# A change to a kernel

A Trainium2 kernel in raw Bass for eight cores. Each change is traced through the code before it is run; then its result is given, and at the end why.

## The inputs

From the reference program:

~~~python
D_MODEL = 1024
BATCH = 8
SEQ = 4096
DEPTH = 1
CHUNK = 64
SUB = 16
N_SUB = CHUNK // SUB
HG_DK = 128
HG_HEADS = D_MODEL // HG_DK
HG_DV = D_MODEL // HG_HEADS
HG_WIDTH = HG_HEADS * HG_DK
HG_VWIDTH = HG_HEADS * HG_DV
CONV_WIDTH = D_MODEL
CONV_TAPS = 31
FFN_HIDDEN = -(-8 * D_MODEL // (3 * 256)) * 256
DEEPNORM_ALPHA = (2 * DEPTH) ** 0.25
DEEPNORM_BETA = (8 * DEPTH) ** -0.25
LN_EPS = 1e-5
IN_WIDTH = 2 * HG_WIDTH + 2 * HG_VWIDTH + 2 * CONV_WIDTH + 2 * D_MODEL
IN_SPLITS = [HG_WIDTH,
             2 * HG_WIDTH,
             2 * HG_WIDTH + HG_VWIDTH,
             2 * HG_WIDTH + 2 * HG_VWIDTH,
             2 * HG_WIDTH + 2 * HG_VWIDTH + CONV_WIDTH,
             2 * HG_WIDTH + 2 * HG_VWIDTH + 2 * CONV_WIDTH,
             2 * HG_WIDTH + 2 * HG_VWIDTH + 2 * CONV_WIDTH + D_MODEL]
kernel_name = "hgrn2_conformer_conv_gated_hybrid"
def setup_inputs(seed: int = 0) -> dict:
    key = jax.random.key(seed)
    ks = jax.random.split(key, 20)
    f32 = jnp.float32
    def nrm(k, shape, scale):
        return jax.random.normal(k, shape, f32) * scale
    return {
        "x": jax.random.normal(ks[0], (BATCH, SEQ, D_MODEL), f32),
        "w_in": nrm(ks[1], (DEPTH, D_MODEL, IN_WIDTH), D_MODEL ** -0.5),
        "lb_param": nrm(ks[2], (DEPTH + 1, HG_WIDTH), 0.1),
        "hg_norm_g": 1.0 + nrm(ks[3], (DEPTH, HG_DV), 0.01),
        "w_hg_out": nrm(ks[4], (DEPTH, HG_VWIDTH, D_MODEL), HG_VWIDTH ** -0.5),
        "conv_w": nrm(ks[5], (DEPTH, CONV_TAPS, CONV_WIDTH), CONV_TAPS ** -0.5),
        "conv_b": nrm(ks[6], (DEPTH, CONV_WIDTH), 0.01),
        "conv_ln_g": 1.0 + nrm(ks[7], (DEPTH, CONV_WIDTH), 0.01),
        "conv_ln_b": nrm(ks[8], (DEPTH, CONV_WIDTH), 0.01),
        "w_conv_out": nrm(ks[9], (DEPTH, CONV_WIDTH, D_MODEL), CONV_WIDTH ** -0.5),
        "w_out": nrm(ks[10], (DEPTH, D_MODEL, D_MODEL), D_MODEL ** -0.5 * DEEPNORM_BETA),
        "ln1_g": 1.0 + nrm(ks[11], (DEPTH, D_MODEL), 0.01),
        "ln1_b": nrm(ks[12], (DEPTH, D_MODEL), 0.01),
        "w_ffn_in": nrm(ks[13], (DEPTH, D_MODEL, 2 * FFN_HIDDEN), D_MODEL ** -0.5),
        "w_ffn_out": nrm(ks[14], (DEPTH, FFN_HIDDEN, D_MODEL), FFN_HIDDEN ** -0.5 * DEEPNORM_BETA),
        "ln2_g": 1.0 + nrm(ks[15], (DEPTH, D_MODEL), 0.01),
        "ln2_b": nrm(ks[16], (DEPTH, D_MODEL), 0.01),
    }
~~~

## The kernel

This version passes the check below. Parts that the changes do not touch are left out, as marked.

~~~python
import numpy as np
from contextlib import ExitStack
import concourse.bass as bass
import concourse.mybir as mybir
from concourse.bass_utils import run_bass_kernel_spmd
F32 = mybir.dt.float32
BF16 = mybir.dt.bfloat16
AF = mybir.ActivationFunctionType
ALU = mybir.AluOpType
D = 1024
NH = 8
FFN = 2816
# ... lines 13 to 18 left out
SEQ = 4096
TS = 512
NST = SEQ // TS
NBLK = SEQ // 128
NSTEP = 4 * NST
TW = 158
CG = 16
UW = 33
# ... lines 27 to 34 left out
SLOT1 = {0: 0, 1: 1, 8: 4, 2: 2, 9: 3, 3: 4, 4: 0, 10: 1, 5: 3, 6: 2, 11: 4, 7: 1}
W1NTH = {4: 1, 10: 1, 7: 2, 2: 1, 6: 2, 9: 1, 5: 2, 3: 1, 11: 2}
AT_F, AT_Q, AT_A, AT_O, AT_V, AT_G = range(6)
OFF = 16
HALF_AT = {(28, AT_Q): 0, (28, AT_A): 1, (29, AT_F): 2, (29, AT_G): 3, (30, AT_F): 4, (30, AT_A): 5, (31, AT_F): 6,
# ... lines 40 to 54 stand in the diff
            a = len(units)
            for _ in range(blocks.get(at, 0)):
                assert g % NBLK or g < 2 * NBLK or c >= CG * (g // NBLK - 1)
                units.append(("g", g // NBLK, g % NBLK))
                g += 1
            for _ in range(convs.get(at, 0)):
# ... lines 61 to 63 left out
            behind[-1].append(range(a, len(units)))
    assert (g, c) == (4 * NBLK, 4 * CG)
    return units, behind, glu
def w1_plan(glu):
    free = {9: (0, 0), 2: (0, 0), 3: (0, 1), 10: (1, 0), 4: (1, 0), 5: (0, 2), 11: (2, 0), 6: (2, 0), 7: (0, 3)}
    left = [(b, k) for b in (9, 2, 3, 10, 4, 5, 11, 6, 7) for k in range(4)]
# ... lines 70 to 76 stand in the diff
def merge_order():
    out = [(0, j, 0) for j in range(8)] + [(0, j, 1) for j in range(8)]
    for i in range(1, NST):
# ... lines 80 to 97 left out
def build_nc(S):
# ... lines 99 to 101 left out
        return nc.dram_tensor(name, shape, F32, kind="ExternalInput").ap()
    x_d = din("x", [S, D])
    xt_d = din("xt", [NST, 128, 8, TS])
    xw_d = din("xw", [128, 8, 1024])
    w1_d = din("w1", [NW1, 128, 4096])
# ... lines 107 to 116 left out
    units, behind, glu_before = c_plan()
    w1_pieces = w1_plan(glu_before)
    A = Sbuf(nc)
    es = ExitStack()
    with es:
# ... lines 122 to 126 left out
        mask = A.at("mask", take(512), [128, 128], F32)
        pp = A.at("pp", take(PP_N * 4), [128, PP_N], F32)
        identB = A.at("identB", take(256), [128, 128], BF16)
        ones128 = A.at("ones128", take(256), [128, 128], BF16)
        ones1024 = A.at("ones1024", take(256), [128, 128], BF16)
        lbt = A.at("lbt", take(128), [128, 4, NH], F32)
# ... lines 133 to 142 left out
        slots = [A.at(f"W{i}", wo + i * 8192, [128, 8, 512], BF16) for i in range(5)]
        ro = take(65536)
        xT = A.at("xT", ro, [128, NST, 8, TS], BF16)
        uo = take(2 * 256 * UW * 2)
        ub = [A.at(f"u{i}", uo + i * 256 * UW * 2, [128, 64, UW, 4], BF16) for i in range(2)]
        to = take(2 * 5120)
# ... lines 149 to 152 left out
        stg = [A.at("stg0", ro + 32768, [128, 8, 512], F32), A.at("stg1", ro + 49152, [128, 8, 512], F32),
               A.at("stg2", wo + 2 * 8192, [128, 8, 512], F32),
               A.at("stg3", uo + 256 * UW * 2, [128, 8, 512], F32)]
        stg01 = A.at("stg01", ro + 32768, [128, 8, 1024], F32)
# ... lines 157 to 159 left out
        Qp = A.at("Qp", take(2048), [128, 2, TS], BF16)
        Q2 = A.at("Q2", take(2048), [128, 2, TS], BF16)
        og = [A.at(f"og{p}", take(2048), [128, 2, TS], BF16) for p in range(2)]
        vt = A.at("v", take(2048), [128, 4, 256], BF16)
        ktm = A.at("ktm", take(2048), [128, 2, 4, 128], BF16)
# ... lines 165 to 171 left out
        Eb = [A.at(f"E{p}", take(128), [128, 2, 10], F32) for p in range(2)]
        rb = [A.at(f"r{p}", take(128), [128, 2, 8], F32) for p in range(2)]
# ... lines 174 to 212 left out
        pe_f, pe_q, pe_t, pe_a, pe_k, pe_og, pe_o, pe_v, pe_m = [sem("pe_" + n) for n in "f q t a k og o v m".split()]
        pe_glu, pe_conv = sem("pe_glu"), sem("pe_conv")
        pe_mg, pe_op, pe_f1, pe_f2, pe_ls = [sem("pe_" + n) for n in "mg op f1 f2 ls".split()]
        x0_cast, glu_tanh, y_act = sem("x0_cast"), sem("glu_tanh"), sem("y_act")
        f_tanh, q_silu, o_silu, o_sq, f_ln = [sem(n) for n in "f_tanh q_silu o_silu o_sq f_ln".split()]
        v_copy, ek_exp, en_exp, r_ln, r_exp, lb_tanh = [sem(n) for n in "v_copy ek_exp en_exp r_ln r_exp lb_tanh".split()]
        gate, f1_silu, hb_done, ln2_id = [sem(n) for n in "gate f1_silu hb_done ln2_id".split()]
        cv_sq, cv_mean, cv_lv, cv_rstd, un_done = [sem(n) for n in "cv_sq cv_mean cv_lv cv_rstd un_done".split()]
        ones_set, w8_cast, w0_cast, w1_cast, xt_cast = [sem(n) for n in "ones_set w8_cast w0_cast w1_cast xt_cast".split()]
        prep, mask_done, glu_u, y_dve = [sem(n) for n in "prep mask_done glu_u y_dve".split()]
        kt_copy, am_done, u_up, ot_done, f_scan = [sem(n) for n in "kt_copy am_done u_up ot_done f_scan".split()]
# ... lines 224 to 238 left out
        d_os, d_on, d_xT2, d_pp, d_id, d_tab, d_lnt = [sem("d_" + n) for n in "os on xT2 pp id tab lnt".split()]
# ... lines 240 to 244 left out
        d_stage = list(d_v.values()) + list(d_vs.values()) + d_T + d_ht + d_R
        loads = []
        def plan_loads():
            seq = [0, 4] * 4 + [0, 4, 2, 1] * 2 + [5, 6, 2, 1, 0, 4] * 64
            plain, cast, seen = {}, {}, set()
            def add(b, used, kc=8):
# ... lines 251 to 290 left out
        for n_, o_ in enumerate(loads):
# ... lines 292 to 295 left out
        def flat(a):
            return a.rearrange("p a t -> p (a t)")
        def by64(a):
            return a.rearrange("p (c t) -> p c t", t=64)
        def two(i):
            return pst[:, i * 512:(i + 2) * 512]
        def one(i):
            return pst[:, i * 512:(i + 1) * 512]
        H0, H1, H2 = two(0), two(2), two(4)
        Kf = [K3[:, h].rearrange("p c s t -> p (c s t)") for h in range(2)]
        def u_of(q):
            return 32 * (q + 1)
# ... lines 308 to 314 stand in the diff
            def products(lst):
                for o, l, r, s0, s1 in lst:
                    i = pe.matmul(o, lhsT=l, rhs=r, start=s0, stop=s1)
                return i
            def proj(ps, W, c0, t):
                return products([(ps[:, h * 512:(h + 1) * 512], W[:, kc, c0 + h * 128:c0 + (h + 1) * 128],
# ... lines 321 to 327 stand in the diff
                if b in W1NTH:
# ... lines 329 to 342 stand in the diff
                    x_there(k // 4)
                    products([(ps, xT[:, k // 4, kc, k % 4 * 128:k % 4 * 128 + 128], W[:, kc, :], kc == 0, kc == 7)
                              for kc in range(8)]).then_inc(pe_glu, 1)
                else:
                    e, b0 = divmod(k, NBLK // 2)
                    products([(ps[:, i * 256:(i + 1) * 256], xT[:, b // 4, kc, b % 4 * 128:b % 4 * 128 + 128],
                               W[:, kc, e * 256:(e + 1) * 256], kc == 0, kc == 7)
                              for i, b in ((0, 2 * b0), (1, 2 * b0 + 1)) for kc in range(8)]).then_inc(pe_glu, 1)
            def conv(n, G):
# ... lines 352 to 364 left out
                products(lst).then_inc(pe_conv, 1)
            def run_units(s, at):
                for n in behind[s][at]:
                    if units[n][0] == "g":
                        glu(n, *units[n][1:])
                    else:
                        conv(n, units[n][1])
# ... lines 372 to 417 stand in the diff
                                         Kf[h][:, b * 256:b * 256 + 128], identB[:])
                i.then_inc(pe_t, 1)
                pe.wait_ge(f_tanh, min(s + 1, NSTEP))
                if s == NSTEP:
                    pe.wait_ge(ot_done, NSTEP - 1)
                products([(H0[:, h * 512 + b * 128 + hf * 64:h * 512 + b * 128 + hf * 64 + 64],
                           Kf[h][:, b * 256 + hf * 64:b * 256 + hf * 64 + 128],
                           Qp[:, h, b * 128 + hf * 64:b * 128 + hf * 64 + 64], True, True)
                          for h in range(2) for b in range(4) for hf in range(2)]).then_inc(pe_a, 1)
            def state_terms(s):
                pe.wait_ge(kt_copy, s)
# ... lines 429 to 497 left out
            def merge_23(n):
                if n == 9:
                    pe.wait_ge(v_copy, NSTEP)
# ... lines 501 to 507 left out
            for s in range(1, NSTEP):
                p, t = divmod(s, NST)
# ... lines 510 to 523 stand in the diff
                    pe.wait_ge(cv_shift, 8)
                    pe.wait_ge(cv_sq, 8)
                    pe.wait_ge(gate, 3)
                    pe.wait_ge(branch, 3)
                    for ps, src in ((one(6), un), (one(7), mixed)):
                        products([(ps, ones1024[:], src[:, j, :], j == 0, j == 7) for j in range(8)]).then_inc(pe_ls, 1)
                keys(s)
                run_units(s, AT_A)
# ... lines 532 to 537 stand in the diff
                half_at(s, AT_G)
                outputs(s)
                run_units(s, AT_O)
                v_proj(s)
                run_units(s, AT_V)
# ... lines 543 to 630 left out
        def scalar_program(act):
            def ac(out, in_, func, **kw):
                return act.activation(out=out, in_=in_, func=func, **kw)
            def glu_gate(no, ps, out=None):
                act.wait_ge(pe_glu, no + 1)
                if no > 1:
                    act.wait_ge(glu_u, no - 1)
                ac(sg1[no % 2][:] if out is None else out, ps, AF.Tanh, scale=0.5).then_inc(glu_tanh, 1)
            def run_units(s, at):
                for n in behind[s][at]:
                    ps = one(6 + n % 2)
                    if units[n][0] == "g":
                        no = glu_no[n]
                        if units[n][1] < 3:
                            glu_gate(no, ps[:, 256:512])
                        else:
                            glu_gate(no, ps.rearrange("p (a b) -> p a b", a=2)[:, :, 128:256],
                                     sg1[no % 2][:].rearrange("p (a b) -> p a b", a=2))
                    elif units[n][1] % 2:
                        G = units[n][1]
                        act.wait_ge(pe_conv, G + 1)
                        if G > 2:
                            act.wait_ge(d_y[G % 3], 16 * (G // 3))
                        ac(yst[G % 3][:, :, ::-1], ps.rearrange("p (a b) -> p a b", a=4), AF.Copy, scale=0.5
                           ).then_inc(y_act, 1)
# ... lines 656 to 663 stand in the diff
                    act.wait_ge(k3_done, 2 * s)
                ac(flat(F1[:]), H0, AF.Tanh, scale=0.5).then_inc(f_tanh, 1)
            def query_silu(s):
                act.wait_ge(pe_q, s + 1)
                if s:
                    act.wait_ge(qp_done, 2 * s)
                ac(flat(F0[:]), H1, AF.Silu).then_inc(q_silu, 1)
            def gate_silu(s):
# ... lines 672 to 678 stand in the diff
                    act.wait_ge(pe_m, s - 1)
                ac(flat(osq[:]), H0, AF.Square).then_inc(o_sq, 1)
            def decays(s):
                p = s // NST
                act.wait_ge(f_tanh, s + 1)
                act.wait_ge(prep, 7)
                for h in range(2):
# ... lines 686 to 694 stand in the diff
                    act.wait_ge(f_scan, 2 * s + h + 1)
                    ac(F3[:, h, :], F2[:, h, :], AF.Exp).then_inc(ek_exp, 1)
                for h in range(2):
                    act.wait_ge(ek_exp, 2 * s + h + 1)
                    ac(F2[:, h, :], F2[:, h, :], AF.Exp, scale=-1.0).then_inc(en_exp, 1)
            def out_rstd(s):
                act.wait_ge(pe_m, s)
                if s > 1:
                    act.wait_ge(on_done, s - 1)
                ac(flat(rs1[:]), H2, AF.Ln, bias=c_eps_rms).then_inc(r_ln, 1)
                act.wait_ge(r_ln, s)
                ac(flat(rs1[:]), flat(rs1[:]), AF.Exp, scale=-0.5).then_inc(r_exp, 1)
# ... lines 707 to 731 left out
            def conv_mean(i, ps):
                ac(cmean[:], ps, AF.Copy).then_inc(cv_mean, 1)
            def half_at(s, at):
                if (s, at) in HALF_AT:
                    merge_gate(HALF_AT[s, at], one(6))
                for j in SHIFT_AT.get((s, at), ()):
                    if j == 0:
                        act.wait_ge(pe_v, 24)
# ... lines 740 to 746 stand in the diff
                query_silu(s)
                run_units(s, AT_Q)
                half_at(s, AT_Q)
                if s == 29:
                    act.wait_ge(pe_ls, 1)
                    conv_mean(0, one(6))
                run_units(s, AT_A)
# ... lines 754 to 771 stand in the diff
            merge_gate(9, one(2))
            merge_gate(10, one(6))
            merge_gate(11, one(2))
            out_square(NSTEP)
            out_rstd(NSTEP)
# ... lines 777 to 872 left out
        def vector_program(dve):
            def tt(out, a, b, op):
                return dve.tensor_tensor(out=out, in0=a, in1=b, op=op)
            def ts(out, a, s1, s2, op0, op1):
                return dve.tensor_scalar(out=out, in0=a, scalar1=s1, scalar2=s2, op0=op0, op1=op1)
            def stt(out, a, s, b, op0, op1):
                return dve.scalar_tensor_tensor(out=out, in0=a, scalar=s, in1=b, op0=op0, op1=op1)
# ... lines 880 to 887 stand in the diff
                    stt(u[:, :, 1 + k, :], quad(sg[:]), 1.0, quad(ps[:, 0:256]), ALU.add, ALU.mult).then_inc(glu_u, 1)
                    return
                e, b0 = divmod(k, NBLK // 2)
                for i in range(2):
                    inst = stt(u[:, e * 32:(e + 1) * 32, 1 + 2 * b0 + i, :], quad(sg[:, i * 128:(i + 1) * 128]), 1.0,
                               quad(ps[:, i * 256:i * 256 + 128]), ALU.add, ALU.mult)
                inst.then_inc(glu_u, 1)
            def run_units(s, at):
                for n in behind[s][at]:
                    ps = one(6 + n % 2)
                    if units[n][0] == "g":
                        glu_mul(glu_no[n], *units[n][1:], ps)
                    elif units[n][1] % 2 == 0:
                        G = units[n][1]
                        dve.wait_ge(pe_conv, G + 1)
                        if G > 2:
                            dve.wait_ge(d_y[G % 3], 16 * (G // 3))
                        ts(yst[G % 3][:, :, ::-1], ps.rearrange("p (a b) -> p a b", a=4), 0.5, None, ALU.mult, ALU.bypass
                           ).then_inc(y_dve, 1)
            dve.memset(ones128[:], 1.0 / 128.0).then_inc(ones_set, 1)
            dve.memset(ones1024[:], 1.0 / 1024.0)
            dve.memset(mask[:], 1.0).then_inc(ones_set, 1)
            dve.memset(smask[:], 1.0).then_inc(ones_set, 1)
            dve.memset(ub[0][:, :, 0:1, :], 0.0)
            dve.wait_ge(ones_set, 3)
# ... lines 913 to 937 stand in the diff
            tt(pp[:, 44:46], pp[:, 44:46], pp[:, 46:48], ALU.add).then_inc(prep, 1)
# ... lines 939 to 958 stand in the diff
                tt(Am[:].rearrange("p h a b -> p (h a) b"), H0.rearrange("p (a b) -> p a b", a=8),
                   mask[:].unsqueeze(1).broadcast_to([128, 8, 128]), ALU.mult).then_inc(am_done, 1)
            def state(s):
                tp = (s - 1) % NST
                dve.wait_ge(pe_k, s)
                dve.wait_ge(r_done, s)
                dve.wait_ge(u_zero, 2 * ((s - 1) // NST + 1))
                for b in range(4):
                    for h in range(2):
                        g, n = tp * 4 + b, 8 * (s - 1) + 2 * b + h
                        if n > 1:
                            dve.wait_ge(u_up, n - 1)
                        stt(U[h][:, g % 6, :], U[h][:, (g - 1) % 6, :], rb[(s - 1) % 2][:, h, 2 * b:2 * b + 1],
                            H2[:, h * 512 + b * 128:h * 512 + (b + 1) * 128], ALU.mult, ALU.add).then_inc(u_up, 1)
            def out_gate(s):
                dve.wait_ge(pe_o, s)
                stt(flat(ot[:]), H0, gn, flat(og[(s - 1) % 2][:]), ALU.mult, ALU.mult).then_inc(ot_done, 1)
            def scans(s):
                for h in range(2):
# ... lines 978 to 991 stand in the diff
                        ).then_inc(k3_done, 1)
                dve.wait_ge(e_copy, 3 * s + 2)
                for h in range(2):
# ... lines 995 to 1003 stand in the diff
                dve.wait_ge(ot_done, s)
                if s > 1:
                    dve.wait_ge(d_os, 16 * (s - 1))
                tt(flat(onst[:]), flat(ot[:]), flat(rs1[:]), ALU.mult).then_inc(on_done, 1)
            def merge_branch(n, py):
# ... lines 1009 to 1012 left out
                stt(sa, sa, 1.0, py, ALU.add, ALU.mult).then_inc(branch, 1)
# ... lines 1014 to 1029 left out
            def conv_norm(i, j):
# ... lines 1031 to 1033 left out
                stt(ta[:], cpre[:, j, :], cb[:, j:j + 1], cmean[:], ALU.add, ALU.subtract).then_inc(cv_ta, 1)
                dve.wait_ge(cv_rstd, i + 1)
                dve.wait_ge(cv_ta, 8 * i + j + 1)
                tt(ta[:], ta[:], crstd[:], ALU.mult).then_inc(cv_tb, 1)
            def half_at(s, at):
                if (s, at) in HALF_AT:
                    merge_branch(HALF_AT[s, at], one(7))
                for j in SHIFT_AT.get((s, at), ()):
                    if j == 0:
                        dve.wait_ge(pe_conv, 4 * CG)
# ... lines 1044 to 1050 stand in the diff
                half_at(s, AT_Q)
# ... lines 1052 to 1076 stand in the diff
            merge_branch(10, one(7))
            state(NSTEP)
            merge_branch(11, one(3))
            out_gate(NSTEP)
            def shift_1(j):
                if j == 0:
                    dve.wait_ge(pe_v, NSTEP)
# ... lines 1084 to 1234 left out
            for h in range(2):
                c = slice(h * 512, (h + 1) * 512)
                stt(R[:, 3, c], R[:, 3, c], st[:, 32:33], lnt[:, 2, c], ALU.subtract, ALU.mult).then_inc(ln2_a, 1)
                dve.wait_ge(ln2_a, h + 1)
                stt(R[:, 3, c], R[:, 3, c], st[:, 35:36], lnt[:, 3, c], ALU.mult, ALU.add).then_inc(ln2_b, 1)
# ... lines 1240 to 1248 stand in the diff
                pool.wait_ge(*free[b])
                pool.dma_start(out=slots[i][:, 2 * k:2 * k + 2, :].rearrange("p a b -> p (a b)"),
# ... lines 1251 to 1259 stand in the diff
                E, En, r = Eb[t % 2], Eb[(t + 1) % 2], rb[s % 2]
                pool.wait_ge(ek_exp, 2 * s + 2)
# ... lines 1262 to 1265 left out
                if t == 0:
# ... lines 1267 to 1269 left out
                    pool.memset(E[:, :, 0:1], 1.0).then_inc(u_zero, 1)
# ... lines 1271 to 1279 left out
                tt = pool.tensor_tensor(out=r[:, :, 0:8:2], in0=E[:, :, 0:8:2], in1=E[:, :, 1:8:2], op=ALU.mult)
                tt.then_inc(r_done, 1)
# ... lines 1282 to 1287 left out
            for s in range(NSTEP):
                b0, b1 = [max(0, min(NCAST, (k - 2) * NCAST // 23)) for k in (s, s + 1)]
                pieces = w1_pieces[s]
# ... lines 1291 to 1296 stand in the diff
                if len(pieces) > 1:
                    pool.wait_ge(o_silu, s + 1)
# ... lines 1299 to 1301 left out
                    cast(b, 0)
                ends_of_chunks(s)
# ... lines 1304 to 1311 stand in the diff
                    pool.wait_ge(d_os, 16 * NSTEP)
                    pool.wait_ge(glu_u, u_of(3))
                else:
                    pool.wait_ge(pe_mg, 32 * i)
                pool.dma_start(out=xT2[:], in_=xt_d[i]).then_inc(d_xT2, 16)
            def power(out, st, a, done, ready, n):
                pool.wait_ge(ready, n)
                pool.tensor_tensor(out=out, in0=st[:, a:a + 1], in1=c_mhalf, op=ALU.pow).then_inc(done, 1)
# ... lines 1320 to 1353 left out
            for i in range(1, NST):
# ... lines 1355 to 1359 left out
                if i + 2 < NST:
# ... lines 1361 to 1363 left out
                    for j in range(1, 8):
# ... lines 1365 to 1374 left out
                        pool.tensor_tensor(out=crstd[:], in0=sc[2][:] if j == 1 else crstd[:], in1=sc[2 + j % 2][:],
                                           op=ALU.add).then_inc(cv_s2, 1)
# ... lines 1377 to 1380 left out
        def sync_program(sp):
            def dma(out, in_):
                return sp.dma_start(out=out, in_=in_)
            n = [0]
            def stage(dst, src):
                dma(dst, src).then_inc(d_stage[n[0]], 16)
# ... lines 1387 to 1402 stand in the diff
                dma(Tt[G % 2][:], bass.AP(tabb_d.tensor, G * CG * TW, [[1, 128], [1, CG * TW]])).then_inc(d_T[G % 2], 16)
            def store_y(G):
                sp.wait_ge(*y_copied(G))
                dma(bass.AP(ys_h, G * CG * S, [[128, 128], [4 * S, 4], [1, 128]]), yst[G % 3][:]).then_inc(d_y[G % 3], 16)
            def run_units(s, at):
                for u in behind[s][at]:
                    if units[u][0] == "c":
                        G = units[u][1]
                        if G + 2 < 4 * CG:
                            taps(G + 2)
                        if G:
                            store_y(G - 1)
# ... lines 1415 to 1479 left out
            def hidden(i, tb):
                sp.wait_ge(hb_done, 4 * i + tb + 1)
                if tb == 0:
                    sp.wait_ge(pe_f1, 44 * i)
                    if i == 0:
                        sp.wait_ge(pe_ls, 10)
                sp.dma_start_transpose(out=hT[:, :, tb * 128:(tb + 1) * 128], in_=hb[tb % 2][:]).then_inc(d_ht[tb], 16)
            def store_out(i, tb):
# ... lines 1488 to 1496 stand in the diff
                    for q in range(3):
                        load_conv(0, q)
# ... lines 1499 to 1599 left out
def pack_weights(w_in, w_hg, w_cv, w_out, w_f1, w_f2):
    def blk(cols):
        b = np.concatenate(cols, axis=1)
        kc = b.shape[0] // 128
# ... lines 1604 to 1608 left out
    w1 = []
# ... lines 1610 to 1633 left out
def make_in_maps(x, w_in, lb_param, hg_norm_g, w_hg_out, conv_w, conv_b, conv_ln_g, conv_ln_b,
# ... lines 1635 to 1637 left out
    lnp = np.ascontiguousarray(np.broadcast_to(
        np.concatenate([f(ln1_g)[0], f(ln1_b)[0], f(ln2_g)[0], f(ln2_b)[0]])[None], (128, 4 * D)))
    w1, w2 = pack_weights(f(w_in)[0], f(w_hg_out)[0], f(w_conv_out)[0], f(w_out)[0], f(w_ffn_in)[0], f(w_ffn_out)[0])
    shared = {"w1": w1, "w2": w2, "tab": pack_taps(f(conv_w)[0]), "pp": pp, "lnp": lnp,
# ... lines 1642 to 1648 stand in the diff
def post(out):
    return block_reversed(np.asarray(out, dtype=np.float32))
# ... lines 1651 to 1657 left out
~~~

## The check

Each version is built for the chip and then run in the instruction-level simulator with its race detector on. The run must end, and the outputs must be finite and agree with the reference within bounds. A version can fail by a data race, a semaphore race, a deadlock, NaN or inf, wrong values, a read of memory that it has not written, or a refusal by the build. The simulator fills memory that was never written with NaN and refuses most reads of bytes that still belong to an earlier tile.

## Change 1, to the kernel above

~~~diff
--- before.py
+++ after.py
@@ -40,15 +40,14 @@
            (31, AT_A): 7}
 SHIFT_AT = {(28, AT_F): (0, 1), (28, AT_Q): (2, 3), (28, AT_A): (4, 5), (28, AT_V): (6, 7)}
 NORM_AT = {(30, AT_F): (0,), (30, AT_Q): (1, 2), (30, AT_A): (3,), (31, AT_F): (4,), (31, AT_Q): (5, 6), (31, AT_A): (7,)}
-X_AT = {1: ((3, 0, 4), (3, 1, 5), (4, 0, 7), (4, 1, 9)), 2: ((5, 0, 11), (5, 1, 13)), 3: ((6, 0, 17), (6, 1, 19)),
-        4: ((7, 0, 23), (7, 1, 25))}
+X_AT = {2: ((4, 0, 1), (4, 1, 3), (5, 0, 5), (5, 1, 7)), 3: ((6, 0, 9), (6, 1, 11), (7, 0, 13), (7, 1, 15))}
 def c_plan():
-    units, behind, glu, g, c = [], [], [], 4, 0
+    units, behind, glu, g, c = [], [], [], 0, 0
     for s in range(NSTEP + 1):
         glu.append(g)
-        ng = min(4 * NBLK, 4 + 6 * s if s < 6 else 34 + 5 * (s - 5)) - g
+        ng = max(0, min(4 * NBLK, 8 * (s - 1) if s < 6 else 32 + 16 * (s - 5) // 3)) - g
         nc = max(0, min(4 * CG, 8 * (s - 5) // 3 if s < 18 else 32 + 16 * (s - 17) // 5)) - c
-        blocks = {AT_F: min(ng, 2), AT_Q: min(max(0, ng - 2), ng // 2 - 1), AT_A: min(max(0, ng - 2), (ng - 1) // 2)}
+        blocks = {AT_F: min(ng, 2), AT_Q: max(0, ng - 2) // 2, AT_A: max(0, ng - 1) // 2}
         convs = {AT_O: nc > 0, AT_V: nc > 1, AT_Q: nc > 2, AT_A: nc > 3}
         behind.append([])
         for at in range(5):
@@ -70,7 +69,7 @@
     plan = []
     for s in range(NSTEP + 1):
         plan.append([])
-        for _ in range(2 if s else 0):
+        for _ in range(2 if s > 1 else 0):
             if left and s >= free[left[0][0]][0] * NST and glu[s] >= free[left[0][0]][1] * NBLK:
                 plan[-1].append(left.pop(0))
     return plan
@@ -308,7 +307,7 @@
         glu_no = {}
         for n_, u_ in enumerate(units):
             if u_[0] == "g":
-                glu_no[n_] = 4 + len(glu_no)
+                glu_no[n_] = len(glu_no)
         def y_copied(G):
             return (y_act if G % 2 else y_dve), G // 2 + 1
         def tensor_program(pe):
@@ -321,7 +320,7 @@
                                   xT[:, t, kc, :], kc == 0, kc == 7) for h in range(2) for kc in range(8)])
             def x_there(t):
                 if t in (1, 2):
-                    pe.wait_ge(xt_cast, 2 * t)
+                    pe.wait_ge(xt_cast, 2 * t + 2)
                 elif t > 2:
                     pe.wait_ge(d_x[t], 32)
             def w1_there(b):
@@ -329,14 +328,16 @@
                     pe.wait_ge(d_w1[SLOT1[b]], 64 * W1NTH[b])
             def bank_read(n):
                 if n < 2:
-                    pe.wait_ge(glu_u, n + 1)
+                    pe.wait_ge(o_silu, 1)
                 elif units[n - 2][0] == "g":
                     pe.wait_ge(glu_u, glu_no[n - 2] + 1)
                 else:
                     pe.wait_ge(*y_copied(units[n - 2][1]))
             def glu(n, q, k):
                 W, ps = slots[SLOT1[8 + q]], one(6 + n % 2)
-                if k == 0:
+                if k == 0 and q == 0:
+                    pe.wait_ge(w8_cast, 4)
+                elif k == 0:
                     w1_there(8 + q)
                 bank_read(n)
                 if q < 3:
@@ -372,46 +373,46 @@
             pe.wait_ge(ones_set, 1)
             for _ in range(NWARM):
                 pe.matmul(pst[:, 3584:3712], lhsT=ones128[:], rhs=ones128[:], start=True, stop=True)
-            for kc in range(8):
-                pe.wait_ge(w8_cast, kc + 1)
-                pe.wait_ge(x0_cast, kc + 1)
-                for b in range(4):
-                    i = pe.matmul(one((6, 7, 4, 5)[b]), lhsT=xT[:, 0, kc, b * 128:b * 128 + 128],
-                                  rhs=slots[SLOT1[8]][:, kc, :], start=kc == 0, stop=kc == 7)
-                    if kc == 7:
-                        i.then_inc(pe_glu, 1)
             Wqf, Woi = slots[SLOT1[0]], slots[SLOT1[1]]
-            for kq in range(4):
-                pe.wait_ge(w0_cast, kq + 1)
+            def forget_query(t, kcs):
                 for ps, c0, done in ((H0, 256, pe_f), (H1, 0, pe_q)):
                     i = products([(ps[:, h * 512:(h + 1) * 512], Wqf[:, kc, c0 + h * 128:c0 + (h + 1) * 128],
-                                   xT[:, 0, kc, :], kc == 0, kc == 7) for h in range(2) for kc in (2 * kq, 2 * kq + 1)])
-                    if kq == 3:
+                                   xT[:, t, kc, :], kc == 0, kc == 7) for h in range(2) for kc in kcs])
+                    if kcs[-1] == 7:
                         i.then_inc(done, 1)
-            pe.wait_ge(glu_u, 4)
+            def first_v(tbs, kcs):
+                return products([(H2[:, tb * 256:(tb + 1) * 256], xT[:, 0, kc, tb * 128:(tb + 1) * 128],
+                                  Woi[:, kc, 256:512], kc == 0, kc == 7) for tb in tbs for kc in kcs])
+            for kc in range(8):
+                pe.wait_ge(w0_cast, kc + 1)
+                pe.wait_ge(x0_cast, kc + 1)
+                forget_query(0, (kc,))
+            pe.wait_ge(f_tanh, 1)
+            pe.wait_ge(q_silu, 1)
+            for kq in range(4):
+                pe.wait_ge(xt_cast, kq + 1)
+                forget_query(1, (2 * kq, 2 * kq + 1))
             for kq in range(4):
                 pe.wait_ge(w1_cast, kq + 1)
-                i = products([(H2[:, h * 512:(h + 1) * 512], Woi[:, kc, h * 128:(h + 1) * 128],
-                               xT[:, 0, kc, :], kc == 0, kc == 7) for h in range(2) for kc in (2 * kq, 2 * kq + 1)])
+                kcs = (2 * kq, 2 * kq + 1)
+                i = products([(one(6 + h), Woi[:, kc, h * 128:(h + 1) * 128], xT[:, 0, kc, :], kc == 0, kc == 7)
+                              for h in range(2) for kc in kcs])
+                first_v((0, 2), kcs)
             i.then_inc(pe_og, 1)
+            first_v((1, 3), range(8)).then_inc(pe_v, 1)
             def v_proj(s):
                 p, t = divmod(s, NST)
-                if s:
-                    pe.wait_ge(o_silu, s + 1)
-                else:
-                    pe.wait_ge(q_silu, 1)
+                pe.wait_ge(o_silu, s + 1)
                 products([(H1[:, tb * 256:(tb + 1) * 256], xT[:, t, kc, tb * 128:(tb + 1) * 128],
                            slots[SLOT1[2 * p + 1]][:, kc, 256:512], kc == 0, kc == 7)
                           for tb in range(4) for kc in range(8)]).then_inc(pe_v, 1)
-            v_proj(0)
-            run_units(0, AT_V)
             def keys(s):
-                pv = H2[:, 0:512].bitcast(BF16)
+                pv = (H2 if s > 1 else H1)[:, 0:512].bitcast(BF16)
                 pe.wait_ge(ke_done, 2 * s)
                 if s > 1:
                     pe.wait_ge(r_ln, s - 1)
                 else:
-                    pe.wait_ge(o_silu, 1)
+                    pe.wait_ge(q_silu, 2)
                 for h in range(2):
                     for b in range(4):
                         i = pe.transpose(pv[:, (h * 4 + b) * 128:(h * 4 + b + 1) * 128],
@@ -510,14 +511,15 @@
                 Wqf, Woi = slots[SLOT1[2 * p]], slots[SLOT1[2 * p + 1]]
                 if t == 0:
                     w1_there(2 * p)
-                x_there(t)
                 if s > 1:
+                    x_there(t)
                     pe.wait_ge(ot_done, s - 1)
-                proj(H0, Wqf, 256, t).then_inc(pe_f, 1)
+                    proj(H0, Wqf, 256, t).then_inc(pe_f, 1)
                 run_units(s, AT_F)
                 half_at(s, AT_F)
-                pe.wait_ge(v_copy, s)
-                proj(H1, Wqf, 0, t).then_inc(pe_q, 1)
+                if s > 1:
+                    pe.wait_ge(v_copy, s)
+                    proj(H1, Wqf, 0, t).then_inc(pe_q, 1)
                 run_units(s, AT_Q)
                 half_at(s, AT_Q)
                 if s == 29:
@@ -532,6 +534,8 @@
                 half_at(s, AT_A)
                 state_terms(s)
                 pe.wait_ge(q_silu, s + 1)
+                if s == 1:
+                    pe.wait_ge(kt_copy, 1)
                 if t == 0:
                     w1_there(2 * p + 1)
                 proj(H1, Woi, 0, t).then_inc(pe_og, 1)
@@ -656,8 +660,6 @@
             for kc in range(8):
                 act.wait_ge(d_stage[kc], 16)
                 ac(xT[:, 0, kc, :], stg01[:, kc, 0:512], AF.Copy).then_inc(x0_cast, 1)
-            for b in range(4):
-                glu_gate(b, one((6, 7, 4, 5)[b])[:, 256:512])
             def forget_tanh(s):
                 act.wait_ge(pe_f, s + 1)
                 if s:
@@ -672,7 +674,7 @@
                 act.wait_ge(pe_og, s + 1)
                 if s > 1:
                     act.wait_ge(ot_done, s - 1)
-                ac(flat(og[s % 2][:]), H1 if s else H2, AF.Silu).then_inc(o_silu, 1)
+                ac(flat(og[s % 2][:]), H1 if s else two(6), AF.Silu).then_inc(o_silu, 1)
             def out_square(s):
                 act.wait_ge(ot_done, s)
                 if s > 1:
@@ -686,9 +688,10 @@
                     H = 2 * p + h
                     ac(F2[:, h, :], F1[:, h, :], AF.Ln, scale=lbt[:, 1, H:H + 1], bias=lbt[:, 3, H:H + 1]
                        ).then_inc(f_ln, 1)
+            def values_copy(s):
+                act.wait_ge(pe_v, s + 1)
+                ac(vt[:].rearrange("p a b -> p (a b)"), H1 if s else H2, AF.Copy).then_inc(v_copy, 1)
             def exponentials(s):
-                act.wait_ge(pe_v, s + 1)
-                ac(vt[:].rearrange("p a b -> p (a b)"), H1, AF.Copy).then_inc(v_copy, 1)
                 if s:
                     act.wait_ge(e_copy, 3 * s)
                 for h in range(2):
@@ -740,7 +743,23 @@
                     conv_square(0, j, mixed[:, j, :])
                 for j in NORM_AT.get((s, at), ()):
                     conv_silu(0, j)
-            for s in range(NSTEP):
+            forget_tanh(0)
+            query_silu(0)
+            act.wait_ge(prep, 4)
+            ac(lbt[:, 0, :], lbt[:, 3, :], AF.Tanh, scale=0.5).then_inc(lb_tanh, 1)
+            decays(0)
+            exponentials(0)
+            forget_tanh(1)
+            query_silu(1)
+            gate_silu(0)
+            values_copy(0)
+            gate_silu(1)
+            decays(1)
+            out_square(1)
+            values_copy(1)
+            exponentials(1)
+            out_rstd(1)
+            for s in range(2, NSTEP):
                 forget_tanh(s)
                 run_units(s, AT_F)
                 half_at(s, AT_F)
@@ -754,18 +773,14 @@
                 half_at(s, AT_A)
                 gate_silu(s)
                 half_at(s, AT_G)
-                if s == 0:
-                    act.wait_ge(prep, 4)
-                    ac(lbt[:, 0, :], lbt[:, 3, :], AF.Tanh, scale=0.5).then_inc(lb_tanh, 1)
                 decays(s)
-                if s:
-                    out_square(s)
+                out_square(s)
                 run_units(s, AT_O)
+                values_copy(s)
                 exponentials(s)
                 run_units(s, AT_V)
                 half_at(s, AT_V)
-                if s:
-                    out_rstd(s)
+                out_rstd(s)
                 if s == 29:
                     conv_rstd(0)
             merge_gate(8, one(6))
@@ -880,8 +895,6 @@
             def glu_mul(no, q, k, ps):
                 dve.wait_ge(glu_tanh, no + 1)
                 sg, u = sg1[no % 2], ub[q % 2]
-                if q == 1 and k == 0:
-                    dve.wait_ge(prep, 7)
                 if q > 1 and k == 0:
                     dve.wait_ge(pe_conv, CG * (q - 1))
                 if q < 3:
@@ -913,25 +926,23 @@
             dve.memset(smask[:, 0:TS:64], 0.0).then_inc(ones_set, 1)
             for kc in range(8):
                 dve.wait_ge(d_stage[kc], 16)
-                dve.tensor_copy(out=slots[SLOT1[8]][:, kc, :], in_=stg01[:, kc, 512:1024]).then_inc(w8_cast, 1)
-            def w_cast(b, k, a, done):
-                dve.wait_ge(d_stage[8 + 4 * b + k], 16)
-                dve.tensor_copy(out=flat(slots[SLOT1[b]][:, 2 * k:2 * k + 2, :]), in_=flat(stg[a][:, 2 * k:2 * k + 2, :])
-                                ).then_inc(done, 1)
-            def x_cast(t, k):
-                dve.wait_ge(d_stage[16 + 2 * (t - 1) + k], 16)
-                dve.tensor_copy(out=flat(xT[:, t, 4 * k:4 * k + 4, :]), in_=flat(stg[t - 1][:, 4 * k:4 * k + 4, :])
+                dve.tensor_copy(out=slots[SLOT1[0]][:, kc, :], in_=stg01[:, kc, 512:1024]).then_inc(w0_cast, 1)
+            def x1_cast(k):
+                dve.wait_ge(d_stage[8 + k], 16)
+                dve.tensor_copy(out=flat(xT[:, 1, 2 * k:2 * k + 2, :]), in_=flat(stg[2][:, 2 * k:2 * k + 2, :])
                                 ).then_inc(xt_cast, 1)
-            w_cast(0, 0, 2, w0_cast)
-            w_cast(0, 1, 2, w0_cast)
-            glu_mul(0, 0, 0, one(6))
-            glu_mul(1, 0, 1, one(7))
-            w_cast(0, 2, 2, w0_cast)
-            glu_mul(2, 0, 2, one(4))
-            glu_mul(3, 0, 3, one(5))
-            w_cast(0, 3, 2, w0_cast)
-            for k in range(4):
-                w_cast(1, k, 3, w1_cast)
+            def x2_cast(k):
+                dve.wait_ge(d_stage[18 + k], 16)
+                dve.tensor_copy(out=flat(xT[:, 2, 4 * k:4 * k + 4, :]), in_=flat(stg[1][:, 4 * k:4 * k + 4, :])
+                                ).then_inc(xt_cast, 1)
+            def w1_cast_of(k):
+                dve.wait_ge(d_stage[12 + k], 16)
+                dve.tensor_copy(out=flat(slots[SLOT1[1]][:, 2 * k:2 * k + 2, :]), in_=flat(stg[3][:, 2 * k:2 * k + 2, :])
+                                ).then_inc(w1_cast, 1)
+            def w8_cast_of(k):
+                dve.wait_ge(d_stage[16 + k // 2], 16)
+                dve.tensor_copy(out=flat(slots[SLOT1[8]][:, 2 * k:2 * k + 2, :]), in_=flat(stg[0][:, 2 * k:2 * k + 2, :])
+                                ).then_inc(w8_cast, 1)
             dve.wait_ge(d_pp, 16)
             tt(pp[:, 44:48], pp[:, 20:24], pp[:, 24:28], ALU.add).then_inc(prep, 1)
             dve.wait_ge(prep, 1)
@@ -939,20 +950,16 @@
             dve.wait_ge(prep, 2)
             tt(pp[:, 44:45], pp[:, 44:45], pp[:, 45:46], ALU.add).then_inc(prep, 1)
             tt(lbt[:, 3, :], lbp[:, 0, :], lbp[:, 1, :], ALU.subtract).then_inc(prep, 1)
-            x_cast(1, 0)
-            dve.wait_ge(w1_cast, 4)
-            dve.memset(ub[1][:, :, 0:1, :], 0.0)
+            x1_cast(0)
             dve.wait_ge(lb_tanh, 1)
             ts(lbt[:, 1, :], lbt[:, 0, :], -0.25, 0.25, ALU.mult, ALU.add).then_inc(prep, 1)
             ts(lbt[:, 2, :], lbt[:, 0, :], 0.25, -0.25, ALU.mult, ALU.add).then_inc(prep, 1)
             ts(lbt[:, 3, :], lbt[:, 0, :], 0.25, 0.75, ALU.mult, ALU.add).then_inc(prep, 1)
-            x_cast(1, 1)
-            dve.wait_ge(d_id, 16)
-            dve.tensor_tensor_scan(out=mask[:, ::-1], data0=mask[:, ::-1], data1=identB[:, ::-1], initial=0.0,
-                                   op0=ALU.mult, op1=ALU.add).then_inc(mask_done, 1)
+            x1_cast(1)
+            x1_cast(2)
             def keys(s):
                 dve.wait_ge(pe_t, s)
-                dve.tensor_copy(out=ktm[:].rearrange("p h a b -> p (h a b)"), in_=H2[:, 0:512].bitcast(BF16)
+                dve.tensor_copy(out=ktm[:].rearrange("p h a b -> p (h a b)"), in_=(H2 if s > 1 else H1)[:, 0:512].bitcast(BF16)
                                 ).then_inc(kt_copy, 1)
                 dve.wait_ge(pe_a, s)
                 dve.wait_ge(mask_done, 1)
@@ -978,14 +985,14 @@
                     dve.wait_ge(f_ln, 2 * s + h + 1)
                     dve.tensor_tensor_scan(out=F2[:, h, ::-1], data0=smask[:], data1=F2[:, h, ::-1], initial=0.0,
                                            op0=ALU.mult, op1=ALU.add).then_inc(f_scan, 1)
-            def queries_keys(s):
-                p, t = divmod(s, NST)
-                E, r = Eb[t % 2], rb[s % 2]
+            def queries(s):
                 for h in range(2):
-                    H = 2 * p + h
+                    H = 2 * (s // NST) + h
                     dve.wait_ge(ek_exp, 2 * s + h + 1)
                     stt(Qp[:, h, :], F0[:, h, :], lbt[:, 2, H:H + 1], F3[:, h, :], ALU.mult, ALU.mult
                         ).then_inc(qp_done, 1)
+            def scaled_keys(s):
+                E = Eb[s % 2]
                 for h in range(2):
                     dve.wait_ge(en_exp, 2 * s + h + 1)
                     stt(K3[:, h, :, 0, :], by64(F1[:, h, :]), 1.0, by64(F2[:, h, :]), ALU.subtract, ALU.mult
@@ -995,9 +1002,10 @@
                     dve.wait_ge(k3_done, 2 * s + h + 1)
                     tt(K3[:, h, 0:8:2, 1, :], K3[:, h, 1:8:2, 0, :],
                        E[:, h, 1:9:2].unsqueeze(2).broadcast_to([128, 4, 64]), ALU.mult).then_inc(ke_done, 1)
+            def state_queries(s):
                 dve.wait_ge(r_done, s + 1)
                 dve.wait_ge(qp_done, 2 * s + 2)
-                tt(by64(flat(Q2[:])), by64(flat(Qp[:])), r[:].rearrange("p h c -> p (h c)").unsqueeze(2)
+                tt(by64(flat(Q2[:])), by64(flat(Qp[:])), rb[s % 2][:].rearrange("p h c -> p (h c)").unsqueeze(2)
                    .broadcast_to([128, 16, 64]), ALU.mult).then_inc(q2_done, 1)
             def out_norm(s):
                 dve.wait_ge(r_exp, s)
@@ -1044,7 +1052,35 @@
                     shift(0, j, un[:, j, :])
                 for j in NORM_AT.get((s, at), ()):
                     conv_norm(0, j)
-            for s in range(NSTEP):
+            scans(0)
+            x1_cast(3)
+            w1_cast_of(0)
+            queries(0)
+            w1_cast_of(1)
+            scaled_keys(0)
+            w1_cast_of(2)
+            state_queries(0)
+            w1_cast_of(3)
+            dve.wait_ge(d_id, 16)
+            dve.tensor_tensor_scan(out=mask[:, ::-1], data0=mask[:, ::-1], data1=identB[:, ::-1], initial=0.0,
+                                   op0=ALU.mult, op1=ALU.add).then_inc(mask_done, 1)
+            keys(1)
+            w8_cast_of(0)
+            w8_cast_of(1)
+            state(1)
+            w8_cast_of(2)
+            w8_cast_of(3)
+            out_gate(1)
+            x2_cast(0)
+            scans(1)
+            x2_cast(1)
+            queries(1)
+            scaled_keys(1)
+            state_queries(1)
+            out_norm(1)
+            dve.wait_ge(w1_cast, 4)
+            dve.memset(ub[1][:, :, 0:1, :], 0.0)
+            for s in range(2, NSTEP):
                 run_units(s, AT_F)
                 half_at(s, AT_F)
                 run_units(s, AT_Q)
@@ -1052,25 +1088,20 @@
                 if s == 29:
                     dve.wait_ge(pe_ls, 2)
                     conv_var(0, one(7))
-                if s:
-                    keys(s)
+                keys(s)
                 run_units(s, AT_A)
                 half_at(s, AT_A)
-                if s:
-                    state(s)
+                state(s)
                 half_at(s, AT_G)
-                if s:
-                    out_gate(s)
+                out_gate(s)
                 run_units(s, AT_O)
                 scans(s)
                 run_units(s, AT_V)
                 half_at(s, AT_V)
-                if s == 0:
-                    x_cast(2, 0)
-                    x_cast(2, 1)
-                queries_keys(s)
-                if s:
-                    out_norm(s)
+                queries(s)
+                scaled_keys(s)
+                state_queries(s)
+                out_norm(s)
             merge_branch(8, one(7))
             merge_branch(9, one(3))
             keys(NSTEP)
@@ -1240,9 +1271,9 @@
         def gpsimd_program(pool):
             def copy(out, in_):
                 return pool.tensor_copy(out=out, in_=in_)
-            pool.wait_ge(glu_u, 4)
+            pool.wait_ge(x0_cast, 8)
             pool.dma_start(out=identB[:], in_=id_d).then_inc(d_id, 16)
-            free = {9: (w0_cast, 4), 2: (w0_cast, 4), 3: (pe_glu, 32), 10: (pe_v, 8), 4: (pe_q, 8), 5: (pe_glu, 64),
+            free = {9: (xt_cast, 4), 2: (xt_cast, 4), 3: (pe_glu, 32), 10: (pe_v, 8), 4: (pe_q, 8), 5: (pe_glu, 64),
                     11: (pe_v, 16), 6: (pe_q, 16), 7: (pe_glu, 96)}
             def w1_piece(b, k):
                 i = SLOT1[b]
@@ -1251,9 +1282,9 @@
                                in_=w1_d[b, :, k * 1024:(k + 1) * 1024]).then_inc(d_w1[i], 16)
             def x_half(t, k):
                 if t in (4, 5):
-                    pool.wait_ge(xt_cast, 2)
-                if t > 5:
-                    pool.wait_ge(xt_cast, 4)
+                    pool.wait_ge(w8_cast, 4)
+                if t == 3 or t > 5:
+                    pool.wait_ge(xt_cast, 6)
                 pool.dma_start(out=xT[:, t, 4 * k:4 * k + 4, :], in_=xt_d[t, :, 4 * k:4 * k + 4, :]).then_inc(d_x[t], 16)
             def ends_of_chunks(s):
                 p, t = divmod(s, NST)
@@ -1291,6 +1322,9 @@
                 if pieces:
                     pool.wait_ge(pe_f, s + 1)
                     w1_piece(*pieces[0])
+                if s == 1:
+                    x_half(3, 0)
+                    x_half(3, 1)
                 for tile, k, after in X_AT.get(s, ()):
                     pool.wait_ge(glu_u, after)
                     x_half(tile, k)
@@ -1304,8 +1338,8 @@
                 for b in range(b0, b1):
                     pool.wait_ge(on_done, s)
                     cast(b, 1)
-                if s == 1:
-                    pool.wait_ge(glu_u, 11)
+                if s == 3:
+                    pool.wait_ge(glu_u, 15)
                     pool.dma_start(out=tabb_d, in_=tab_d).then_inc(d_tab, 16)
             def load_x2(i):
                 if i == 1:
@@ -1387,16 +1421,20 @@
                 n[0] += 1
             for kc in range(8):
                 stage(stg01[:, kc, :], xw_d[:, kc, :])
-            for b in range(2):
-                for k in range(4):
-                    stage(flat(stg[2 + b][:, 2 * k:2 * k + 2, :]), w1_d[b, :, k * 1024:(k + 1) * 1024])
             dma(pp[:], pp_d).then_inc(d_pp, 16)
-            for t in (1, 2):
-                for k in range(2):
-                    sp.wait_ge(w8_cast, 4 * t)
-                    sp.wait_ge(x0_cast, 4 * t)
-                    stage(flat(stg[t - 1][:, 4 * k:4 * k + 4, :]), xt_d[t].rearrange("p a b -> p (a b)")[:, k * 2048:
-                                                                                                        (k + 1) * 2048])
+            xt_flat = [xt_d[t].rearrange("p a b -> p (a b)") for t in (1, 2)]
+            for k in range(4):
+                stage(flat(stg[2][:, 2 * k:2 * k + 2, :]), xt_flat[0][:, k * 1024:(k + 1) * 1024])
+            for k in range(4):
+                stage(flat(stg[3][:, 2 * k:2 * k + 2, :]), w1_d[1, :, k * 1024:(k + 1) * 1024])
+            sp.wait_ge(w0_cast, 4)
+            sp.wait_ge(x0_cast, 4)
+            for k in range(2):
+                stage(flat(stg[0][:, 4 * k:4 * k + 4, :]), w1_d[8, :, k * 2048:(k + 1) * 2048])
+            sp.wait_ge(w0_cast, 8)
+            sp.wait_ge(x0_cast, 8)
+            for k in range(2):
+                stage(flat(stg[1][:, 4 * k:4 * k + 4, :]), xt_flat[1][:, k * 2048:(k + 1) * 2048])
             def taps(G):
                 if G > 1:
                     sp.wait_ge(pe_conv, G - 1)
@@ -1488,9 +1526,9 @@
                 sp.wait_ge(ln2_add, 4 * i + tb + 1)
                 dma(out_d[i * TS + tb * 128:i * TS + (tb + 1) * 128, :], Rb[i % 2][:, tb, :]).then_inc(d_out[i % 2], 16)
             for s in range(NSTEP):
-                if s == 4:
+                if s == 5:
                     sp.wait_ge(d_tab, 16)
-                    sp.wait_ge(glu_u, 21)
+                    sp.wait_ge(glu_u, 25)
                     taps(0)
                     taps(1)
                 if s == 26:
@@ -1642,7 +1680,7 @@
               "ident": np.eye(128, dtype=np.float32)}
     xs = block_reversed(f(x))
     xt = np.ascontiguousarray(xs.reshape(xs.shape[0], -1, TS, 8, 128).transpose(0, 1, 4, 3, 2))
-    xw = [np.ascontiguousarray(np.concatenate([xt[b, 0], w1[8].reshape(128, 8, 512)], axis=2)) for b in range(xs.shape[0])]
+    xw = [np.ascontiguousarray(np.concatenate([xt[b, 0], w1[0].reshape(128, 8, 512)], axis=2)) for b in range(xs.shape[0])]
     return [dict(shared, x=xs[b], xt=xt[b], xw=xw[b]) for b in range(xs.shape[0])]
 def block_reversed(a):
     return np.ascontiguousarray(a.reshape(-1, a.shape[-2] // 128, 128, D)[:, :, ::-1]).reshape(a.shape)
~~~

### Trace

1. The hunks in order.
- Schedule constants: `X_AT`, `c_plan` (g from 0), `w1_plan` (pieces only for s > 1), `glu_no` from 0, `x_there` count 2t+2, `bank_read` on o_silu 1, w8_cast wait in `glu`.
- PE prologue: forget and query of tiles 0 and 1 in H0/H1, og(0) in banks 6 and 7, v(0) in H2. `keys(1)` uses H1. The s = 1 projections and their waits go. A `kt_copy` wait is added.
- ACT: four early glu gates go, `values_copy` is split off, s = 0 and 1 are unrolled.
- DVE: casts regrouped (w0, x1, x2, w1, w8), `queries_keys` split in three, s = 0 and 1 unrolled, mask scan moved.
- Pool: identB DMA after x0_cast 8, `free` entries, `x_half` waits, tile 3 at s = 1, tab at s = 3.
- SP: staging order, taps at s = 5. Host: xw carries block 0.

2. Does `c_plan` still close? s = 0 and 1 give ng = 0. s = 2..5 give 8 each: AT_F 2, AT_Q 3, AT_A 3. s = 6 gives 5: 2, 1, 2. Totals: 32 at s = 5, 64 at s = 11, 96 at s = 17, 128 at s = 23. Convs reach 16 at s = 11 and 32 at s = 17, so the inner assert holds at g = 64 (s = 12) and g = 96 (s = 18). The end is (128, 64). Conv 48 sits in AT_Q of s = 23, when 126 gates have been issued. The quarter-3 layout `u[:, e * 32:(e + 1) * 32` fills its first half by gate 112, and that suffices if conv 48 needs only that half; the conv waits are left out.

3. `w1_plan`: block 9 at s = 2, 3; block 2 at 4, 5; block 3 at 6, 7 (glu[6] = 32); 10 at 8, 9; 4 at 10, 11; 5 at 12, 13 (glu[12] = 64); 11 at 16, 17; 6 and 7 at 18 to 21. Each piece is issued before the step that first uses its block. Slots 2 and 3 lie under stg2, which now holds tile 1, and `free` waits for xt_cast 4. That count is reached only by the four x1 casts, since x2 casts come later on DVE.

4. Staging: stg0 is kc 0..3 of stg01, refilled after w0_cast 4 and x0_cast 4; stg1 after 8 of each. Semaphores 0..7, 8..11, 12..15, 16..17, 18..19 are each used once, and the casts wait on the same indices. Tiles 4 and 5 (stg0) wait for w8_cast 4, tiles 6 and 7 (stg1) for xt_cast 6. These overlaps are ordered.

5. PSUM in the PE prologue. `first_v((0, 2), kcs)` opens one group in bank 4 and one in bank 5; tb 1 and 3, in the other halves of those banks, start after those sums are complete. A start clears bits, not data, so no sum is lost. H0/H1 for tile 1 wait for f_tanh 1 and q_silu 1. Banks 6 and 7 are reused by units 0 and 1 after o_silu 1, which follows the ACT read of `two(6)`. `keys(1)` writes H1 after q_silu 2, and og(1) overwrites it after kt_copy 1.

6. Can the unrolled start deadlock? ACT: `forget_tanh(1)` needs pe_f 2 and k3_done 2; DVE reaches `scaled_keys(0)` after x1 and two w1 casts, none of which needs ACT's later work. `gate_silu(1)` needs og(1), which needs kt_copy 1 from DVE `keys(1)`, which needs only PE and the mask. Pool at s = 1 waits for xt_cast 6 only after `ends_of_chunks(0)`, and DVE's `x2_cast(1)` needs f_ln 4 at most. At s = 2 the pool's glu_u 7 comes in AT_A, before anything of `ends_of_chunks(2)` is needed. No cycle appears in the printed lines.

7. The moved mask scan took a wait with it. Before, DVE ran `dve.wait_ge(d_id, 16)` and the scan ahead of step 0's `scans` and `queries_keys`, so ke_done 2 came after identB had landed. Now the DVE order is `scaled_keys(0)` (ke_done 2), `w1_cast_of(2)`, `state_queries(0)`, `w1_cast_of(3)`, and only then `dve.wait_ge(d_id, 16)`.

PE reads identB in `pe.transpose(pv..., Kf[h]..., identB[:])` of `keys(1)`. Which of its waits covers the load? The PE body is printed from `pe.wait_ge(ones_set, 1)` through `keys`. Its waits are ones_set, w0_cast 8, x0_cast 8, f_tanh 1, q_silu 1, xt_cast 4, w1_cast 4, then ke_done 2 and q_silu 2. The last w1 cast is issued just before the d_id wait, so it does not carry it. ACT's counts carry it neither: f_tanh 2 and q_silu 2 rest on k3_done and qp_done of step 0, both ahead of the d_id wait.

8. Could the pool give the order? `pool.dma_start(out=identB[:], in_=id_d).then_inc(d_id, 16)` is issued after x0_cast 8. The pool's later E work feeds ke_done, but issuing a DMA is not its completion. The Trainium skill, on the DMA engines, says that only the full semaphore count means the data has landed. The printed pool lines never wait on d_id. So the write of identB and PE's read in `keys(1)` have no edge between them; in time the load may well land first. The `mask_done` wait is on DVE, after pe_t 1, too late for the transposes.

9. Second place: the s = 1 branch also drops `pe.wait_ge(v_copy, s)`. `state_terms(1)` writes H2 and presumably reads vt, while `values_copy(0)` reads H2 and writes vt after q_silu 2 on ACT. Only `pe.wait_ge(kt_copy, s)` is printed there; the rest of `state_terms` is left out, so this stays open.

10. Other moved reads. `glu_mul` loses the prep 7 wait for q = 1; ub[1] lies over stg3, and DVE itself waits for w1_cast 4 before the memset, well ahead of gate 32. `state_queries` keeps r_done and qp_done. The host's xw and the w0 cast agree on block 0. SP's glu_u 25 is met in s = 5, ahead of conv 0 at s = 6.

11. Weighing: the schedule arithmetic, staging and banks hold. The identB load is unordered against PE's first transposes on every schedule, since no chain of printed waits joins them, and a race detector reports that whether or not the bytes arrive in time. The possible v_copy gap points the same way. The forecast is a data race on identB at `keys(1)`.

Verdict before the run: it fails with a data race (chance of passing: 7 in 100).

### Result

The version read memory that it had not written, or went out of bounds.

~~~text
RuntimeError: Attempt to read data for sbuf tensor sb_identB_3_45 (id: 8) accessed memory that's uninitialized
~~~

## Trying a fix

Step 7 found this: `sb_identB` is read uninitialized by `keys(1)`, so PE there needs `d_id` at 16, directly before its first transposes. What step 9 left open is covered too: `v_copy` 1 is restored at s = 1, in case `state_terms` relies on it.

~~~diff
--- before.py
+++ after.py
@@ -414,4 +414,5 @@
                 else:
                     pe.wait_ge(q_silu, 2)
+                    pe.wait_ge(d_id, 16)
                 for h in range(2):
                     for b in range(4):
@@ -518,6 +519,6 @@
                 run_units(s, AT_F)
                 half_at(s, AT_F)
+                pe.wait_ge(v_copy, s)
                 if s > 1:
-                    pe.wait_ge(v_copy, s)
                     proj(H1, Wqf, 0, t).then_inc(pe_q, 1)
                 run_units(s, AT_Q)
~~~

The full `d_id` count orders the load before every transpose. The load needs only `x0_cast` 8, and `values_copy(0)` needs only prologue sums and step 0's DVE work, so neither wait closes a cycle. No count changes and no space is added. The remaining risk is another lost ordering in the unrolled start, hidden so far by the early stop, in the omitted `state_terms`, `outputs` or pool lines. A pass is the likelier outcome. Chance of passing: 79 in 100.

The patched version passed the check.

The pass confirms that the two hunks together suffice; the patched version was not run on a chip. The `d_id` wait cures the fault. The `v_copy` wait rests on a guess at the left-out lines of `state_terms`. It stands before `keys(1)`, so it also holds PE's transposes there until `values_copy(0)` has run: more order than identB needs.

## Why change 1 failed

The Trainium skill, on the DMA engines, states that only the full 16 means the data has landed. In the passing kernel the `d_id` wait and mask scan stood ahead of `queries_keys(0)`, so PE's wait on `ke_done` 2 carried that count. In the patched version later `keys` need no second `d_id` wait, since PE has passed it in `keys(1)`. A chip would be exposed too: nothing holds the early transposes back from stale bytes. Not run.

The trace in hindsight. Step 7 reached the cause. Step 6 was too narrow with "DVE's `x2_cast(1)` needs f_ln 4 at most": on DVE that cast also stands behind `keys(1)`, `state(1)` and `out_gate(1)`, which wait for pe_a 1, pe_k 1, r_done 1 and pe_o 1. The patched version ran to its end, so they close no cycle. Step 8 went wrong with "in time the load may well land first": no printed line gives a landing time. Step 11 then took a race report as certain "whether or not the bytes arrive in time"; the run ended on the unwritten read instead. The transposes want identB's first contents, from a DMA issued only after x0_cast 8, on engines shared with the staged loads. The check refused this read of unwritten memory, so an unordered first read can end there; step 11 never weighed that ending. Step 9's suspicion over the dropped `pe.wait_ge(v_copy, s)` at s = 1 is not decided by these two runs: the failing version stopped on identB, and the patched version restores the wait.

To carry over. When a wait for a load moves later on one engine, check every other engine that was covered through that engine's later counts. If the uncovered access is the first read of the loaded buffer, weigh an unwritten read as well as a race report.
